# A change to a kernel

A Trainium2 kernel in Tile. Each change is traced through the code before it is run; then its result is given, and at the end why.

## The inputs

From the reference program:

~~~python
D_MODEL = 1024
BATCH = 1
SEQ = 1024
DEPTH = 2
CHUNK = 64
N_LEFT_CHUNKS = 8
BAND = (N_LEFT_CHUNKS + 1) * CHUNK
HEAD_DIM = 64
N_HEADS_A = 8
N_HEADS_B = 8
A_W = N_HEADS_A * HEAD_DIM
B_W = N_HEADS_B * HEAD_DIM
MIX_W = A_W + B_W
REL_CLIP = 256
Q_BLOCK = 128
LRU_WIDTH = D_MODEL
LRU_BLOCKS = 4
LRU_BLOCK_W = LRU_WIDTH // LRU_BLOCKS
CONV_WIDTH = 4
LRU_C = 8.0
D_FF = -(-(8 * D_MODEL) // (3 * 256)) * 256
RMS_EPS = 1e-6
N_ATTN_LAYERS = (DEPTH + 1) // 2
N_REC_LAYERS = DEPTH // 2
kernel_name = "hybrid_chunked_sb_rglru_trunk"
_drawn_inputs = setup_inputs
def setup_inputs(seed: int = 0) -> dict:
    key = jax.random.key(seed)
    ks = jax.random.split(key, 24)
    f32 = jnp.float32
    def nrm(k, shape, fan_in):
        return jax.random.normal(k, shape, f32) * (fan_in ** -0.5)
    def gain(k, shape):
        return 1.0 + 0.05 * jax.random.normal(k, shape, f32)
    u = jax.random.uniform(ks[12], (N_REC_LAYERS, LRU_WIDTH), f32, 0.9, 0.999)
    base = u ** (1.0 / LRU_C)
    lam = jnp.log(base) - jnp.log1p(-base)
    return {
        'x': jax.random.normal(ks[0], (BATCH, SEQ, D_MODEL), f32),
        'attn_w_in': nrm(ks[1], (N_ATTN_LAYERS, D_MODEL, 3 * MIX_W), D_MODEL),
        'attn_rel_bias': 0.2 * jax.random.normal(ks[2], (N_ATTN_LAYERS, N_HEADS_A, 2 * REL_CLIP + 1), f32),
        'attn_w_out': nrm(ks[3], (N_ATTN_LAYERS, MIX_W, D_MODEL), MIX_W),
        'rg_w_in': nrm(ks[4], (N_REC_LAYERS, D_MODEL, 2 * LRU_WIDTH), D_MODEL),
        'rg_conv_w': nrm(ks[5], (N_REC_LAYERS, CONV_WIDTH, 1, LRU_WIDTH), CONV_WIDTH),
        'rg_conv_b': 0.01 * jax.random.normal(ks[6], (N_REC_LAYERS, LRU_WIDTH), f32),
        'rg_w_a': nrm(ks[7], (N_REC_LAYERS, LRU_BLOCKS, LRU_BLOCK_W, LRU_BLOCK_W), LRU_BLOCK_W),
        'rg_b_a': 0.01 * jax.random.normal(ks[8], (N_REC_LAYERS, LRU_BLOCKS, LRU_BLOCK_W), f32),
        'rg_w_i': nrm(ks[9], (N_REC_LAYERS, LRU_BLOCKS, LRU_BLOCK_W, LRU_BLOCK_W), LRU_BLOCK_W),
        'rg_b_i': 0.01 * jax.random.normal(ks[10], (N_REC_LAYERS, LRU_BLOCKS, LRU_BLOCK_W), f32),
        'rg_lambda': lam,
        'rg_w_out': nrm(ks[11], (N_REC_LAYERS, LRU_WIDTH, D_MODEL), LRU_WIDTH),
        'norm_mix_pre': gain(ks[13], (DEPTH, D_MODEL)),
        'norm_mix_post': gain(ks[14], (DEPTH, D_MODEL)),
        'norm_ffn_pre': gain(ks[15], (DEPTH, D_MODEL)),
        'norm_ffn_post': gain(ks[16], (DEPTH, D_MODEL)),
        'ffn_w_gate': nrm(ks[17], (DEPTH, D_MODEL, D_FF), D_MODEL),
        'ffn_w_up': nrm(ks[18], (DEPTH, D_MODEL, D_FF), D_MODEL),
        'ffn_w_down': nrm(ks[19], (DEPTH, D_FF, D_MODEL), D_FF),
    }
def setup_inputs(seed=0):
    import zlib
    import numpy as np
    out = dict(_drawn_inputs(seed))
    spreads = {}
    factors = {'rg_b_a': 50.485, 'rg_b_i': 28.122}
    for name, (base, spread) in spreads.items():
        noise = np.random.default_rng([zlib.crc32(name.encode()), seed]).standard_normal(out[name].shape)
        drawn = base * np.exp(spread * noise) if base else spread * noise
        out[name] = __import__('jax').numpy.asarray(drawn.astype(out[name].dtype))
    for name, factor in factors.items():
        out[name] = (out[name] * factor).astype(out[name].dtype)
    return out
~~~

## The kernel

This version passes the check below. Parts that the changes do not touch are left out, as marked.

~~~python
from contextlib import ExitStack, contextmanager, nullcontext
import concourse.bass as bass
import concourse.tile as tile
from concourse import mybir
from concourse.masks import make_identity
from concourse._compat import with_exitstack
F32 = mybir.dt.float32
F32R = mybir.dt.float32r
BF16 = mybir.dt.bfloat16
AF = mybir.ActivationFunctionType
ALU = mybir.AluOpType
PSUM = bass.MemoryType.PSUM
P = 128
S = 1024
D = 1024
KT = D // P
HALF = 512
NT = S // P
FF = 2816
NF = FF // P
EPS = 1e-6
BIG = 1e30
class HiddenT:
    def __init__(self, trunk, pool):
        self.nc = trunk.nc
        self.half = [tuple(pool.tile([P, KT, HALF], F32R, tag="hT", bufs=4, name=trunk.uid("hT"))
                           for _ in range(2)) for _ in range(2)]
    def take(self, t, pst, scratch, pool):
        nc = self.nc
        tok = slice((t % 4) * P, (t % 4) * P + P)
        hh, hl = (h[:, :, tok] for h in self.half[t // 4])
        for q, ps in enumerate(pst):
            hi = hh[:, 4 * q:4 * q + 4]
            self.last = nc.scalar.copy(hi, ps).ins
            nc.vector.tensor_tensor(hl[:, 4 * q:4 * q + 4], ps, hi.bitcast(F32), op=ALU.subtract)
class HiddenS:
    GROUPS = ((0, 2), (2, 1), (3, 4))
    def __init__(self, trunk, pool):
        self.nc, self.uid = trunk.nc, trunk.uid
        self.g = [[pool.tile([P, n, 4, 512], F32R, tag=f"b{i}{z}", name=trunk.uid("hS"))
                   for z in range(2)] for i, (_, n) in enumerate(self.GROUPS)]
        self.f = {}
    def op(self, i, z, kt):
        for (i0, n), g in zip(self.GROUPS, self.g):
            if i0 <= i < i0 + n:
                return g[z][:, i - i0, kt, :]
    def take(self, t, ps, scratch, pool):
        nc = self.nc
        cols = slice((t % 4) * P, (t % 4) * P + P)
        def new(tag, bufs):
            return pool.tile([P, 2, 4, P], F32, tag=tag, bufs=bufs, name=self.uid(tag))
        def cast(o, x):
            self.last = nc.scalar.copy(o, x).ins
        def sub(o, x, y):
            nc.vector.tensor_tensor(o, x, y, op=ALU.subtract)
        def split(h, l, src):
            cast(h, src)
            sub(l, src, h.bitcast(F32))
        b0, b1, b2 = self.g
        if t < 4:
            f = self.f[t] = new("f", 2)
            for q in range(2):
                split(b0[0][:, q, :, cols], b0[1][:, q, :, cols], ps[q])
                cast(f[:, q], ps[q])
            return
        b12, b22 = ps
        f, e = self.f[t - 4], new("e", 1)
        cast(e[:, 1], b12)
        sub(f[:, 0], b12, f[:, 0])
        split(b1[0][:, 0, :, cols], b1[1][:, 0, :, cols], b22)
        sub(e[:, 1], b22, e[:, 1])
        sub(e[:, 0], b22, f[:, 0])
        sub(f[:, 1], f[:, 1], e[:, 0])
        for src, i in ((e, slice(1, 3)), (f, slice(0, 4, 3))):
            split(b2[0][:, i, :, cols], b2[1][:, i, :, cols], src)
class Trunk:
    def __init__(self, ctx, tc, io):
        self.ctx, self.tc, self.nc, self.io = ctx, tc, tc.nc, io
        nc = self.nc
        self.const = ctx.enter_context(tc.tile_pool(name="const", bufs=1))
        self.main = ctx.enter_context(tc.tile_pool(name="main", bufs=1))
        self.dram = ctx.enter_context(
            tc.tile_pool(name="dram", bufs=1, space=bass.MemoryType.DRAM))
        c = self.const
        self.ident = c.tile([P, P], F32, name="ident")
        make_identity(nc, self.ident)
        self.neghalf = c.tile([P, 1], F32, name="neghalf")
        nc.vector.memset(self.neghalf, -0.5)
        self.zero = c.tile([P, 1], F32, name="zero")
        nc.vector.memset(self.zero, 0.0)
        self.gcol = c.tile([P, 3, KT], F32, name="gcol")
# ... lines 92 to 94 left out
    def pool(self, name, side="left"):
        with self.tc.tile_pool(name=name, bufs=1, side=side, reuse_waits="tile") as p:
            yield p
    def uid(self, s):
        self.n += 1
        return f"{s}{self.n}"
    def split(self, src, a, b, gain=None):
        nc, m = self.nc, self.main
        raw = m.tile([P, 1024], F32, tag="raw", bufs=3, name=self.uid("raw"))
        nc.sync.dma_start(raw.rearrange("p (a b) -> p a b", a=a), src)
        if gain is not None:
            v = raw.rearrange("p (a b) -> p a b", a=a)
            nc.vector.tensor_tensor(v, v, gain.rearrange("p (a o) -> p a o", o=1).to_broadcast([P, a, b]),
                                    op=ALU.mult)
        hi = m.tile([P, 1024], F32R, tag="w", bufs=8, name=self.uid("whi"))
        lo = m.tile([P, 1024], F32R, tag="w", bufs=8, name=self.uid("wlo"))
        nc.scalar.copy(hi, raw)
        nc.vector.tensor_tensor(lo, raw, hi.bitcast(F32), op=ALU.subtract)
        return (hi.rearrange("p (a b) -> p a b", a=a),
                lo.rearrange("p (a b) -> p a b", a=a))
    def proj_T(self, ps, w, cols, hT, half):
        nc = self.nc
        wh, wl = w
        hh, hl = hT.half[half]
        for kt in range(KT):
            nc.tensor.matmul(ps, wh[:, kt, cols], hh[:, kt, :], start=kt == 0, stop=False)
            nc.tensor.matmul(ps, wh[:, kt, cols], hl[:, kt, :], start=False, stop=False)
            nc.tensor.matmul(ps, wl[:, kt, cols], hh[:, kt, :], start=False, stop=kt == KT - 1)
    def rstd(self, pool, parts, junk):
        nc = self.nc
        rs = pool.tile([P, 1], F32, tag="rs", bufs=4, name=self.uid("rs"))
        ss = [pool.tile([P, 1], F32, tag="ss", bufs=4, name=self.uid("ss")) for _ in parts]
        for p, o in zip(parts, ss):
            nc.scalar.activation(junk, p, AF.Square, accum_out=o)
        if len(parts) == 2:
            nc.gpsimd.tensor_tensor(ss[0], ss[0], ss[1], op=ALU.add)
        nc.gpsimd.tensor_scalar(rs, ss[0], 1.0 / D, EPS, op0=ALU.mult, op1=ALU.add)
        nc.gpsimd.tensor_tensor(rs, rs, self.neghalf, op=ALU.pow)
        return rs
    def gain(self, pool, tag, vec, bufs=1):
        g = pool.tile([P, D], F32, tag=tag, bufs=bufs, name=self.uid("g"))
        self.load(g, vec.rearrange("(o d) -> o d", o=1).to_broadcast([P, D]))
        return g
    def load(self, dst, src):
        if self.mark is None:
            return self.nc.sync.dma_start(dst, src)
        with self.tc.issue_after(self.mark):
            return self.nc.sync.dma_start(dst, src)
    def pre_norm(self, pool, x, h, g, sink, t, psum):
        nc = self.nc
        rs = self.rstd(pool, [x], h)
        if g is None:
            nc.scalar.activation(h, x, AF.Copy, scale=rs)
        else:
            nc.vector.scalar_tensor_tensor(h, x, rs, g, op0=ALU.mult, op1=ALU.mult)
        pst = []
        for q in range(2):
            ps = psum()
            for j in range(4):
                kt = 4 * q + j
                nc.tensor.transpose(ps[:, j * P:(j + 1) * P], h[:, kt * P:(kt + 1) * P], self.ident)
            pst.append(ps.rearrange("p (a b) -> p a b", a=4))
        sink.take(t, pst, h, pool)
    def post_norm(self, ms, mg, x_src, x_dst, t, gpost, sink, pool, g=None):
        nc = self.nc
        x = pool.tile([P, D], F32, tag="nx", bufs=2, name=self.uid("x"))
        self.load(x, x_src[t * P:(t + 1) * P, :])
        junk = pool.tile([P, D // len(ms)], BF16, tag="junk", bufs=1, name=self.uid("junk"))
        if mg is ms[0][1]:
            rs = self.rstd(pool, [m for _, m in ms], junk)
        for c, m in ms:
            nc.vector.tensor_tensor(mg[:, c], m, gpost[:, c], op=ALU.mult)
        if mg is not ms[0][1]:
            rs = self.rstd(pool, [m for _, m in ms], junk)
        nc.vector.scalar_tensor_tensor(x, mg, rs, x, op0=ALU.mult, op1=ALU.add)
        nc.sync.dma_start(x_dst[t * P:(t + 1) * P, :], x)
        if sink is not None:
            self.pre_norm(pool, x, mg, g, sink, t, self.psum_t)
    def attention(self, x_src, w_in, bias_t, o_dst, hT):
        nc, tc = self.nc, self.tc
        with ExitStack() as ctx:
            ap = ctx.enter_context(tc.tile_pool(name="att", bufs=1, reuse_waits="tile"))
            prp = ctx.enter_context(tc.tile_pool(name="attproj", bufs=1, space=PSUM, reuse_waits="tile"))
            pp = ctx.enter_context(tc.tile_pool(name="attp", bufs=1, space=PSUM, reuse_waits="tile"))
            def w_cols(c0, n):
                return w_in[:, c0:c0 + n].rearrange("(k p) c -> p k c", p=P)
            vbase = [1024, 1280, 2560, 2816]
            def v_weights(grp):
                wv = w_cols(vbase[grp], 256)
                return [self.split(wv[:, 4 * j:4 * j + 4, :], 4, 256) for j in range(2)]
            def v_tile(grp, w, vt, t2):
                ps = prp.tile([P, 512], F32, tag="proj", bufs=2, name=self.uid("psv"))
# ... lines 187 to 200 left out
            def v_alloc():
                return [ap.tile([P, NT, P], F32, tag="v", bufs=3, name=self.uid("v")) for _ in range(2)]
            def project(p):
                qb, kb = (p * P, 512 + p * P) if p < 4 else (1536 + (p - 4) * P, 2048 + (p - 4) * P)
                st = [[ap.tile([P, S], F32R, tag="st", bufs=12, name=self.uid("st"))
                       for _ in range(3)] for _ in range(2)]
                for which, c0 in ((0, qb), (1, kb)):
                    w = self.split(w_cols(c0, P), KT, P)
                    for half in range(2):
                        ps = prp.tile([P, 512], F32, tag="proj", bufs=2, name=self.uid("psq"))
# ... lines 211 to 227 left out
            def attend(p, st, vt):
                bias = [None, None]
                if p < 4:
                    for h in range(2):
                        b = ap.tile([P, 640], F32, tag="bias", bufs=2, name=self.uid("bias"))
# ... lines 233 to 237 left out
                for i in range(NT):
# ... lines 239 to 241 left out
                    if i % 4 == 0:
                        ops = pp.tile([P, 512], F32, tag="o", bufs=1, name=self.uid("pso"))
# ... lines 244 to 246 left out
                    for h in range(2):
                        qs, k1, k2 = st[h]
                        q = qs[:, i * P:(i + 1) * P]
                        if p < 4 and h == 1:
                            pr = ap.tile([P, 640], F32, tag="nata", bufs=3, name=self.uid("pr"))
                        else:
                            pr = ap.tile([P, 1024], F32, tag="nat", bufs=4, name=self.uid("pr"))
                        if p < 4:
                            mn = [ap.tile([P, 1], F32, tag="mn", bufs=8, name=self.uid("mn")) for _ in range(n_c)]
                            sm = ap.tile([P, 1], F32, tag="sm", bufs=4, name=self.uid("sm"))
                        for c in range(n_c):
                            if p == seq[-1] and h == 1:
                                sc = prp.tile([P, 512], F32, tag="proj", bufs=2, name=self.uid("sc"))[:, :w]
                            else:
                                sc = pp.tile([P, 512], F32, tag="sc", bufs=3, name=self.uid("sc"))[:, :w]
# ... lines 262 to 291 left out
                    for b0 in range(0, len(blocks), 4):
                        bl = blocks[b0:b0 + 4]
                        tr = pp.tile([P, 512], F32, tag="tr", bufs=2, name=self.uid("tr"))
                        pt = ap.tile([P, 512], F32, tag="pt", bufs=3, name=self.uid("pt"))
# ... lines 296 to 309 left out
                    if i % 4 == 3:
                        ob = ap.tile([P, 512], F32, tag="ob", bufs=1, name=self.uid("ob"))
# ... lines 312 to 316 left out
            for t in range(NT):
                x = ap.tile([P, D], F32, tag="st", bufs=12, name=self.uid("x0"))
# ... lines 319 to 323 left out
            for t, x in enumerate(xt):
                h = ap.tile([P, D], F32, tag="st", bufs=12, name=self.uid("h0"))
                with tc.issue_after(hT.last) if t == 1 else nullcontext():
                    self.pre_norm(ap, x, h, g, hT, t,
                                  lambda: pp.tile([P, 512], F32, tag="tr", bufs=2, name=self.uid("pst")))
# ... lines 329 to 341 left out
    def psum(self):
        return self.pp.tile([P, 512], F32, tag="mm", bufs=6, name=self.uid("ps"))
    def psum_t(self):
        return self.pp.tile([P, 512], F32, tag="tr", bufs=2, name=self.uid("pst"))
    def out_product(self, ap, aT, w, x_src, x_dst, gpost_v, g_v, sink, kts):
        nc = self.nc
        wv = [w[kt * P:(kt + 1) * P, :].rearrange("p (a b) -> p a b", a=2) for kt in range(KT)]
        def act(kt, ts, a):
            i = 0
            while i < len(ts):
                n = 1
                while i + n < len(ts) and ts[i + n] == ts[i] + n:
                    n += 1
                nc.sync.dma_start(a[:, i * P:(i + n) * P], aT[kt][:, ts[i] * P:(ts[i] + n) * P])
                i += n
            return a
        def matmuls(ps, passes, first, last):
            for n in range(2):
                for i, (x, y) in enumerate(passes):
                    nc.tensor.matmul(ps[n], x, y[:, n, :], start=first and i == 0,
                                     stop=last and i == len(passes) - 1)
        def norm(t, ps):
            mg = ap.tile([P, D], F32, tag="mg", bufs=2, name=self.uid("mg"))
            ms = [(slice(i * 512, (i + 1) * 512), p) for i, p in enumerate(ps)]
            self.post_norm(ms, mg, x_src, x_dst, t, gpost, sink, ap, g)
        gpost = g = None
        bufs = {"act": 2, "ah": 3, "al": 3}
        for ts in ((0, 1, 4), (2, 3, 5)):
            pst = [[self.psum() for _ in range(2)] for _ in range(3)]
            for kt in kts:
                if g is None and kt == kts[0]:
                    first = self.apool.tile([P, 3, 384], F32, tag="first", name=self.uid("first"))
                    a, ah, al = first[:, 0], first[:, 1].bitcast(F32R), first[:, 2].bitcast(F32R)
                else:
                    a, ah, al = (ap.tile([P, 384], F32 if n == "act" else F32R, tag=n, bufs=bufs[n], name=self.uid(n))
                                 for n in bufs)
                act(kt, ts, a)
                wh, wl = self.split(wv[kt], 2, 512)
                nc.scalar.copy(ah, a)
                nc.vector.tensor_tensor(al, a, ah.bitcast(F32), op=ALU.subtract)
                for t in range(3):
                    tok = slice(t * P, (t + 1) * P)
                    matmuls(pst[t], [(ah[:, tok], wh), (ah[:, tok], wl), (al[:, tok], wh)],
                            kt == kts[0], kt == kts[-1])
            if g is None:
                gpost = self.gain(ap, "gpost", gpost_v)
                g = self.gain(self.apool, "first", g_v)
            for i in ((0, 1, 2) if ts[0] == 0 else (0, 2, 1)):
                norm(ts[i], pst[i])
        rows, acts = [], []
        for i, kt in enumerate(kts):
            raw = self.main.tile([P, 2, 512], F32, tag="w", bufs=8, name=self.uid("raw"))
            nc.sync.dma_start(raw, wv[kt])
            rows.append(raw)
            n = ("ah", "al", "act")[i % 3]
            acts.append(act(kt, (6, 7), ap.tile([P, 384], F32, tag=n, bufs=bufs[n], name=self.uid("act"))[:, :2 * P]))
        for t in range(2):
            ps = [self.psum() for _ in range(2)]
            for i in range(KT):
                matmuls(ps, [(acts[i][:, t * P:(t + 1) * P], rows[i])], i == 0, i == KT - 1)
            norm(6 + t, ps)
    def gate_up(self, ap, hS, wg, wu, gO):
        nc, tt = self.nc, self.nc.vector.tensor_tensor
        n_op = [0]
        def operand(src):
            pool, tag, bufs = (self.main, "w", 8) if n_op[0] % 14 < 8 else (ap, "w2", 6)
            n_op[0] += 1
            t = pool.tile([P, 2, 4, P], F32R, tag=tag, bufs=bufs, name=self.uid("q"))
            self.last = nc.scalar.copy(t[:, 0], src).ins
            tt(t[:, 1], src, t[:, 0].bitcast(F32), op=ALU.subtract)
            return t
        def raw():
            return self.main.tile([P, 2, 4, P], F32, tag="raw", bufs=3, name=self.uid("raw"))
        def rows(w, k, c0, n):
            return w[k * 512:(k + 1) * 512, c0:c0 + n].rearrange("(k p) c -> p k c", p=P)
        def product(a, i):
            ps = self.psum()
            for kt in range(4):
                bh, bl = hS.op(i, 0, kt), hS.op(i, 1, kt)
                nc.tensor.matmul(ps, a[:, 0, kt, :], bh, start=kt == 0, stop=False)
                nc.tensor.matmul(ps, a[:, 0, kt, :], bl, start=False, stop=False)
                nc.tensor.matmul(ps, a[:, 1, kt, :], bh, start=False, stop=kt == 3)
            return ps
        def begin(w, j):
            r = raw()
            for k in range(2):
                nc.sync.dma_start(r[:, k], rows(w, k, j * 256, P))
            a11, a12 = operand(r[:, 0]), operand(r[:, 1])
            return product(a11, 0), product(a12, 1)
        def sums(p1, p2):
            c = [ap.tile([P, 512], F32, tag="c", bufs=11, name=self.uid("c")) for _ in range(4)]
            nc.scalar.copy(c[1], p1)
            tt(c[0], p2, c[1], op=ALU.add)
            return c
        def blocks(w, j, begun=None, after=None):
            a = []
            for k in range(2):
                r = raw().rearrange("p z k c -> p (z k c)").rearrange("p (k c) -> p k c", k=4)
                nc.sync.dma_start(r, rows(w, k, j * 256, 256))
                a.append(r)
            a11, a21 = a[0][:, :, 0:P], a[0][:, :, P:256]
            a12, a22 = a[1][:, :, 0:P], a[1][:, :, P:256]
            with self.tc.issue_after(after) if after else nullcontext():
                if begun is None:
                    begun = [product(operand(a11), 0), None]
                    begun[1] = product(operand(a12), 1)
                q = {}
                q["A22"] = operand(a22)
                tt(a22, a21, a22, op=ALU.add)
                tt(a21, a11, a21, op=ALU.subtract)
                tt(a11, a22, a11, op=ALU.subtract)
                q["S2"] = operand(a11)
                q["S3"] = operand(a21)
                q["S1"] = operand(a22)
                tt(a12, a12, a11, op=ALU.subtract)
                q["S4"] = operand(a12)
            c = sums(*begun) if len(begun) == 2 else begun
            _, u2, u3, c22 = c
            tt(u2, product(q["S2"], 4), u2, op=ALU.add)
            tt(u3, product(q["S3"], 5), u2, op=ALU.add)
            p5 = product(q["S1"], 3)
            tt(u2, p5, u2, op=ALU.add)
            tt(c22, p5, u3, op=ALU.add)
            tt(u2, product(q["S4"], 2), u2, op=ALU.add)
            tt(u3, product(q["A22"], 6), u3, op=ALU.add)
            return c
        begun = {}
        for i in range(4):
            w, j = (wg, wu)[i % 2], i // 2
            begun[i] = begin(w, j)
            if i < 2:
                begun[i] = sums(*begun[i])
        for j in range(NF // 2):
            cg = blocks(wg, j, begun.get(2 * j))
            for o in cg:
                nc.scalar.activation(o, o, AF.Silu)
            cu = blocks(wu, j, begun.get(2 * j + 1), hS.last if j == 0 else None)
            for o, u in zip(cg, cu):
                tt(o, u, o, op=ALU.mult)
            a11, a21, a12, a22 = cg
            s1, s2, s4, _ = cu
            tt(s1, a21, a22, op=ALU.add)
            tt(a21, a11, a21, op=ALU.subtract)
            tt(s2, s1, a11, op=ALU.subtract)
            tt(s4, a12, s2, op=ALU.subtract)
            for name, o in (("A11", a11), ("S2", s2), ("S3", a21), ("S1", s1), ("A22", a22),
                            ("S4", s4), ("A12", a12)):
                nc.sync.dma_start(gO[name][:, j] if name == "A12" else gO[name][j], o)
    def down(self, l, gO, x_src, x_dst, make_sink):
        nc, io = self.nc, self.io
        w = io["ffn_w_down"][l]
        NP = NF // 2
        tt = nc.vector.tensor_tensor
        def block(j, row, c0=0, n=D):
            return w[(2 * j + row) * P:(2 * j + row + 1) * P, c0:c0 + n]
        def split(pool, tag, bufs, src):
            t = pool.tile([P, 2, 512], F32R, tag=tag, bufs=bufs, name=self.uid("o"))
            nc.scalar.copy(t[:, 0], src)
            tt(t[:, 1], src, t[:, 0].bitcast(F32), op=ALU.subtract)
            return t
        def matmuls(ps, a, b, first, last):
            nc.tensor.matmul(ps, a[0], b[:, 0], start=first, stop=False)
            nc.tensor.matmul(ps, a[0], b[:, 1], start=False, stop=False)
            nc.tensor.matmul(ps, a[1], b[:, 0], start=False, stop=last)
        def product(operands, first=0):
            ps = [self.psum() for _ in range(4)]
            js = [*range(first, NP), *range(first)]
            for j in js:
                a, b = operands(j)
                for t in range(4):
                    tok = slice(t * P, (t + 1) * P)
                    matmuls(ps[t], (a[:, 0, tok], a[:, 1, tok]), b, j == js[0], j == js[-1])
            return ps
        main = self.main
        with self.pool(f"d{l}") as ap:
            m1, m2 = ([ap.tile([P, D], F32, tag="m", bufs=8, name=self.uid("m")) for _ in range(4)]
                      for _ in range(2))
            lo, hi = slice(0, 512), slice(512, D)
            with self.pool(f"da{l}", "right") as da:
                ts = [da.tile([P, 3, 512], F32, tag="t", bufs=NP, name=self.uid("t")) for _ in range(NP)]
                n_op = [0]
                def sp(src):
                    n_op[0] += 1
                    return split(*((ap, "wb", 4) if n_op[0] % 3 == 0 else (main, "w", 8)), src)
                def fetch(name, j, src=None):
                    r = main.tile([P, 2, 512], F32, tag="raw", bufs=3, name=self.uid("raw"))
                    self.mark = nc.sync.dma_start(r[:, 0], gO[name][j]).ins
                    if src is not None:
                        nc.sync.dma_start(r[:, 1], src)
                    return r[:, 0], r[:, 1]
                def rest(j):
                    self.load(ts[j][:, 0:2], block(j, 0).rearrange("p (a b) -> p a b", a=2))
                    tt(ts[j][:, 1], ts[j][:, 1], ts[j][:, 0], op=ALU.subtract)
                def p1(j):
                    a, b = fetch("A11", j, block(j, 0, 0, 512) if j < 4 else None)
                    if j >= 4:
                        b = ts[j][:, 0]
                        rest(j)
                    return sp(a), sp(b)
                def p6(j):
                    a, b22 = fetch("S2", j, block(j, 1, 512, 512))
                    tt(ts[j][:, 2], b22, ts[j][:, 1], op=ALU.subtract)
                    if 4 <= j < 8:
                        rest(j - 4)
                    return sp(a), sp(ts[j][:, 2])
                def p7(j):
                    t = ts[j][:, 0]
                    tt(t, ts[j][:, 2], t, op=ALU.subtract)
                    return sp(fetch("S3", j)[0]), sp(t)
                def p5(j):
                    return sp(fetch("S1", j)[0]), sp(ts[j][:, 1])
                def p4(j):
                    a, b21 = fetch("A22", j, block(j, 1, 0, 512))
                    tt(b21, ts[j][:, 2], b21, op=ALU.subtract)
                    return sp(a), sp(b21)
                for m, ps in zip(m1, product(p1)):
                    nc.scalar.copy(m[:, lo], ps)
                for m, ps in zip(m1, product(p6, 4)):
                    tt(m[:, hi], ps, m[:, lo], op=ALU.add)
                gpost = self.gain(ap, "gpost", io["norm_ffn_post"][l])
                for m, n, ps in zip(m1, m2, product(p7)):
                    tt(n[:, lo], ps, m[:, hi], op=ALU.add)
                for m, n, ps in zip(m1, m2, product(p5)):
                    tt(m[:, hi], ps, m[:, hi], op=ALU.add)
                    tt(n[:, hi], ps, n[:, lo], op=ALU.add)
                for n, ps in zip(m2, product(p4)):
                    tt(n[:, lo], n[:, lo], ps, op=ALU.subtract)
            with make_sink() as sink:
                def norm(r, a, m):
                    ms, mg = [(slice(0, D), m)], m
                    if r == 0 and sink is None:
                        ms = [(c, m[:, c]) for c in (hi, lo)]
                        mg = ap.tile([P, D], F32, tag="mg", bufs=1, name=self.uid("mg"))
                    self.post_norm(ms, mg, x_src, x_dst, 4 * r + a, gpost, sink, ap)
                for a in range(4):
                    norm(1, a, m2[a])
                def p3(j):
                    r = main.tile([P, 2, 512], F32, tag="raw", bufs=3, name=self.uid("raw"))
                    nc.sync.dma_start(r[:, 0], gO["S4"][j])
                    nc.sync.dma_start(r[:, 1], block(j, 1, 512, 512))
                    return split(main, "w", 8, r[:, 0]), split(ap, "wb", 4, r[:, 1])
                for m, ps in zip(m1, product(p3)):
                    tt(m[:, hi], ps, m[:, hi], op=ALU.add)
                b21 = []
                for j in range(NP):
                    if j % 2 == 0:
                        r = main.tile([P, 2, 512], F32, tag="raw", bufs=3, name=self.uid("raw"))
                    nc.sync.dma_start(r[:, j % 2], block(j, 1, 0, 512))
                    b21.append(split(*((main, "w", 8) if j < 6 else (ap, "wc", 5)), r[:, j % 2]))
                for a in range(4):
                    ops = []
                    for j in range(0, NP, 4):
                        n = min(4, NP - j)
                        r = ap.tile([P, 4, P], F32, tag="act", bufs=2, name=self.uid("act"))[:, :n]
                        self.load(r, gO["A12"][:, j:j + n, a * P:(a + 1) * P])
                        t = ap.tile([P, 2, 4, P], F32R, tag="wb", bufs=4, name=self.uid("o"))
# ... lines 598 to 606 left out
    def recurrent(self, ap, hT, yT):
        nc, io = self.nc, self.io
        w_in = io["rg_w_in"]
        ys = []
        cols = ap.tile([P, KT, 8], F32, name="cols")
        nc.sync.dma_start(cols, io["rg_cols"].rearrange("(k p) c -> p k c", p=P))
        lam = cols[:, :, 7]
        sp = ap.tile([P, KT], F32, name="sp")
        e1 = ap.tile([P, KT], F32, name="e1")
        ap.tile([P, KT], F32, name="edge_rg")
        l1 = ap.tile([P, KT], F32, name="l1")
        nc.scalar.activation(e1, lam, AF.Abs)
        nc.scalar.activation(e1, e1, AF.Exp, scale=-1.0)
# ... lines 620 to 625 left out
        psum = self.psum
        def w_load(c0):
            return self.split(w_in[:, c0:c0 + P].rearrange("(k p) c -> p k c", p=P), KT, P, self.gcol[:, 2])
        def act(*a, **k):
            with self.tc.issue_after(self.last) if self.last else nullcontext():
                self.last = nc.scalar.activation(*a, **k).ins
        self.last = None
        def tmp(z):
            return ap.tile([P, S], F32, tag="ri", bufs=5, name=self.uid("ri"))
        xcs = {}
        def xr(cs):
            ws = {c: w_load(1024 + c * P) for c in cs}
            carry = {c: ap.tile([P, 3], F32, tag="carry", bufs=4, name=self.uid("carry")) for c in cs}
            for c in cs:
                xcs[c] = [ap.tile([P, S], F32, tag="xc", bufs=3, name=self.uid("xc"))]
            for half in range(2):
                for c in cs:
                    xc = xcs[c][0]
                    xh, xl = [ap.tile([P, HALF], F32R, tag="xh", bufs=11, name=self.uid("xh"))
# ... lines 645 to 665 left out
        def gates(b):
# ... lines 667 to 692 left out
            for jt in range(2):
                c = 2 * b + jt
                r, i, a = ri[c, 0], ri[c, 1], xcs[c][0]
                a2 = ap.tile([P, S], F32, tag="y", bufs=8, name=self.uid("y"))
# ... lines 697 to 702 left out
        def gp(c):
            w = w_load(c * P)
            for half in range(2):
                hs = slice(half * HALF, (half + 1) * HALF)
                ps = psum()
                self.proj_T(ps, w, slice(0, P), hT, half)
                t = ap.tile([P, 512], F32, tag="gt", bufs=1, name=self.uid("gt"))
                act(t, ps, AF.Gelu_apprx_tanh)
                nc.vector.tensor_tensor(ys[c][:, hs], ys[c][:, hs], t, op=ALU.mult)
            nc.sync.dma_start(yT[c], ys[c])
# ... lines 713 to 723 left out
    def run(self, out, stop=None):
        io, tc, nc, ctx = self.io, self.tc, self.nc, self.ctx
        x = io["x"]
        oT = [self.dram.tile([P, S], F32, name=f"oT{p}") for p in range(8)]
        yT = [self.dram.tile([P, S], F32, name=f"yT{c}") for c in range(KT)]
        xs = [self.dram.tile([S, D], F32, name=f"xs{i}") for i in range(3)] + [out]
        if stop is not None:
            xs[stop] = out
        pool = self.pool
        ctx.enter_context(tc.tile_pool(name="edge", bufs=1, side="right")).tile([P, 48], F32, name="edge")
        with pool("h0", "right") as hp:
            self.attention(x, io["attn_w_in"], io["bias_t"], oT, HiddenT(self, hp))
        self.pp = ctx.enter_context(tc.tile_pool(name="pp", bufs=1, space=PSUM, reuse_waits="tile"))
        def ffn(l, hS):
            gO = {n: [self.dram.tile([P, 512], F32, name=f"g{n}_{l}_{j}") for j in range(NF // 2)]
                  for n in ("A11", "S2", "S3", "S1", "A22", "S4")}
            gO["A12"] = self.dram.tile([P, NF // 2, 512], F32, name=f"gA12_{l}")
            with pool(f"f{l}") as ap:
                self.gate_up(ap, hS, io["ffn_w_gate"][l], io["ffn_w_up"][l], gO)
            return gO
        self.apool = ctx.enter_context(tc.tile_pool(name="first", bufs=1, side="right", reuse_waits="tile"))
        nc.sync.dma_start(self.gcol, io["gcol"])
        with pool("s0") as sp:
            hS = HiddenS(self, sp)
            with pool("o0", "right") as ap:
                self.out_product(ap, oT,
                                 io["attn_w_out"], x, xs[0], io["norm_mix_post"][0],
                                 io["norm_ffn_pre"][0], hS, [4, 5, 6, 7, 0, 1, 2, 3])
            if stop == 0:
                return
            gO = ffn(0, hS)
        with ExitStack() as c:
            sinks = []
            @contextmanager
            def sink():
                sinks.append(HiddenT(self, c.enter_context(pool("h1", "right"))))
                yield sinks[0]
            self.down(0, gO, xs[0], xs[1], sink)
            if stop == 1:
                return
            with pool("rg") as ap:
                self.recurrent(ap, sinks[0], yT)
        with pool("s1") as sp:
            hS = HiddenS(self, sp)
            with pool("o2", "right") as ap:
                self.out_product(ap, yT,
                                 io["rg_w_out"], xs[1], xs[2], io["norm_mix_post"][1],
                                 io["norm_ffn_pre"][1], hS, list(range(KT)))
            if stop == 2:
                return
            gO = ffn(1, hS)
        self.down(1, gO, xs[2], xs[3], nullcontext)
@with_exitstack
def trunk_kernel(ctx: ExitStack, tc: tile.TileContext, io, out, stop=None):
    Trunk(ctx, tc, io).run(out, stop)
def layout(inputs):
    import numpy as np
    a = {k: np.ascontiguousarray(v) for k, v in inputs.items()}
    o = {"x": a["x"][0], "attn_w_in": a["attn_w_in"][0], "attn_w_out": a["attn_w_out"][0],
         "rg_w_in": a["rg_w_in"][0], "rg_w_out": a["rg_w_out"][0]}
    idx = np.clip(768 + np.arange(P)[:, None] - np.arange(640)[None, :], 0, 512)
    o["bias_t"] = a["attn_rel_bias"][0][:, idx]
    o["rg_cols"] = np.concatenate(
        [a["rg_conv_w"][0, :, 0, :].T, a["rg_conv_b"][0][:, None], a["rg_b_a"][0].reshape(D, 1),
         a["rg_b_i"][0].reshape(D, 1), a["rg_lambda"][0][:, None]], axis=1)
    o["rg_w_ai"] = np.stack([a["rg_w_a"][0], a["rg_w_i"][0]], axis=1)
    o["gcol"] = np.concatenate([a["norm_ffn_pre"], a["norm_mix_pre"][1:]]).reshape(3, KT, P).transpose(2, 0, 1)
    for n in ("norm_mix_pre", "norm_mix_post", "norm_ffn_pre", "norm_ffn_post", "ffn_w_gate", "ffn_w_up", "ffn_w_down"):
        o[n] = a[n]
    return {k: np.ascontiguousarray(v) for k, v in o.items()}
def kernel(**inputs):
    import concourse.bacc as _bacc
    import concourse.tile as _tile
    from concourse import mybir as _mybir
    from concourse.bass_utils import run_bass_kernel_spmd as _run
    nc = _bacc.Bacc("TRN2", target_bir_lowering=False, num_devices=1)
    arrays, io = {}, {}
    for name, a in layout(inputs).items():
        arrays[f"in_{name}_dram"] = a
        io[name] = nc.dram_tensor(f"in_{name}_dram", a.shape, _mybir.dt.from_np(a.dtype), kind="ExternalInput").ap()
    out = nc.dram_tensor("out_0_dram", (S, D), F32, kind="ExternalOutput").ap()
    with _tile.TileContext(nc, schedule_with_timeline_sim=True) as tc:
        trunk_kernel(tc, io, out)
    r = _run(nc, [arrays], core_ids=[0])
    return r.results[0]["out_0_dram"].reshape(1, S, D)
~~~

## The check

Each version is built for the chip and then run in the instruction-level simulator with its race detector on. The run must end, and the outputs must be finite and agree with the reference within bounds. A version can fail by a data race, a semaphore race, a deadlock, NaN or inf, wrong values, a read of memory that it has not written, or a refusal by the build. The simulator fills memory that was never written with NaN and refuses most reads of bytes that still belong to an earlier tile. Tile gives a tile its slot at its first write; tiles of one tag take their slots in the order in which the code first writes them, while other ready work may be reordered; a deadlock over slots is found when the kernel is built.

## Change 1, to the kernel above

~~~diff
--- before.py
+++ after.py
@@ -57,14 +57,15 @@
             cast(h, src)
             sub(l, src, h.bitcast(F32))
         b0, b1, b2 = self.g
-        if t < 4:
-            f = self.f[t] = new("f", 2)
+        if t >= 4:
+            f = self.f[t - 4] = new("f", 1) if t == 7 else (
+                b2[(t - 4) // 2][:, t % 2 * 2:t % 2 * 2 + 2, :, 3 * P:].bitcast(F32))
             for q in range(2):
                 split(b0[0][:, q, :, cols], b0[1][:, q, :, cols], ps[q])
                 cast(f[:, q], ps[q])
             return
         b12, b22 = ps
-        f, e = self.f[t - 4], new("e", 1)
+        f, e = self.f[t], new("e", 1)
         cast(e[:, 1], b12)
         sub(f[:, 0], b12, f[:, 0])
         split(b1[0][:, 0, :, cols], b1[1][:, 0, :, cols], b22)
@@ -155,7 +156,7 @@
                 nc.tensor.transpose(ps[:, j * P:(j + 1) * P], h[:, kt * P:(kt + 1) * P], self.ident)
             pst.append(ps.rearrange("p (a b) -> p a b", a=4))
         sink.take(t, pst, h, pool)
-    def post_norm(self, ms, mg, x_src, x_dst, t, gpost, sink, pool, g=None):
+    def post_norm(self, ms, mg, x_src, x_dst, t, gpost, sink, pool):
         nc = self.nc
         x = pool.tile([P, D], F32, tag="nx", bufs=2, name=self.uid("x"))
         self.load(x, x_src[t * P:(t + 1) * P, :])
@@ -169,7 +170,7 @@
         nc.vector.scalar_tensor_tensor(x, mg, rs, x, op0=ALU.mult, op1=ALU.add)
         nc.sync.dma_start(x_dst[t * P:(t + 1) * P, :], x)
         if sink is not None:
-            self.pre_norm(pool, x, mg, g, sink, t, self.psum_t)
+            self.pre_norm(pool, x, mg, None, sink, t, self.psum_t)
     def attention(self, x_src, w_in, bias_t, o_dst, hT):
         nc, tc = self.nc, self.tc
         with ExitStack() as ctx:
@@ -343,7 +344,7 @@
         return self.pp.tile([P, 512], F32, tag="mm", bufs=6, name=self.uid("ps"))
     def psum_t(self):
         return self.pp.tile([P, 512], F32, tag="tr", bufs=2, name=self.uid("pst"))
-    def out_product(self, ap, aT, w, x_src, x_dst, gpost_v, g_v, sink, kts):
+    def out_product(self, ap, aT, w, x_src, x_dst, gpost_v, sink, kts):
         nc = self.nc
         wv = [w[kt * P:(kt + 1) * P, :].rearrange("p (a b) -> p a b", a=2) for kt in range(KT)]
         def act(kt, ts, a):
@@ -361,15 +362,15 @@
                     nc.tensor.matmul(ps[n], x, y[:, n, :], start=first and i == 0,
                                      stop=last and i == len(passes) - 1)
         def norm(t, ps):
-            mg = ap.tile([P, D], F32, tag="mg", bufs=2, name=self.uid("mg"))
+            mg = ap.tile([P, D], F32, tag="mg", bufs=3, name=self.uid("mg"))
             ms = [(slice(i * 512, (i + 1) * 512), p) for i, p in enumerate(ps)]
-            self.post_norm(ms, mg, x_src, x_dst, t, gpost, sink, ap, g)
-        gpost = g = None
+            self.post_norm(ms, mg, x_src, x_dst, t, gpost, sink, ap)
+        gpost = None
         bufs = {"act": 2, "ah": 3, "al": 3}
-        for ts in ((0, 1, 4), (2, 3, 5)):
+        for ts in ((4, 5, 0), (6, 7, 1)):
             pst = [[self.psum() for _ in range(2)] for _ in range(3)]
             for kt in kts:
-                if g is None and kt == kts[0]:
+                if gpost is None and kt == kts[0]:
                     first = self.apool.tile([P, 3, 384], F32, tag="first", name=self.uid("first"))
                     a, ah, al = first[:, 0], first[:, 1].bitcast(F32R), first[:, 2].bitcast(F32R)
                 else:
@@ -383,37 +384,47 @@
                     tok = slice(t * P, (t + 1) * P)
                     matmuls(pst[t], [(ah[:, tok], wh), (ah[:, tok], wl), (al[:, tok], wh)],
                             kt == kts[0], kt == kts[-1])
-            if g is None:
+            if gpost is None:
                 gpost = self.gain(ap, "gpost", gpost_v)
-                g = self.gain(self.apool, "first", g_v)
-            for i in ((0, 1, 2) if ts[0] == 0 else (0, 2, 1)):
-                norm(ts[i], pst[i])
+            for t, ps in zip(ts, pst):
+                norm(t, ps)
         rows, acts = [], []
         for i, kt in enumerate(kts):
             raw = self.main.tile([P, 2, 512], F32, tag="w", bufs=8, name=self.uid("raw"))
             nc.sync.dma_start(raw, wv[kt])
             rows.append(raw)
             n = ("ah", "al", "act")[i % 3]
-            acts.append(act(kt, (6, 7), ap.tile([P, 384], F32, tag=n, bufs=bufs[n], name=self.uid("act"))[:, :2 * P]))
+            acts.append(act(kt, (2, 3), ap.tile([P, 384], F32, tag=n, bufs=bufs[n], name=self.uid("act"))[:, :2 * P]))
         for t in range(2):
             ps = [self.psum() for _ in range(2)]
             for i in range(KT):
                 matmuls(ps, [(acts[i][:, t * P:(t + 1) * P], rows[i])], i == 0, i == KT - 1)
-            norm(6 + t, ps)
-    def gate_up(self, ap, hS, wg, wu, gO):
+            norm(2 + t, ps)
+    def gate_up(self, ap, hS, wg, wu, gain, gO):
         nc, tt = self.nc, self.nc.vector.tensor_tensor
+        rings = [("w", 8)] * 8 + [("w2", 6)] * 6
         n_op = [0]
-        def operand(src):
-            pool, tag, bufs = (self.main, "w", 8) if n_op[0] % 14 < 8 else (ap, "w2", 6)
+        def operand(src, scaled=True):
+            tag, bufs = rings[n_op[0] % 14]
             n_op[0] += 1
-            t = pool.tile([P, 2, 4, P], F32R, tag=tag, bufs=bufs, name=self.uid("q"))
-            self.last = nc.scalar.copy(t[:, 0], src).ins
-            tt(t[:, 1], src, t[:, 0].bitcast(F32), op=ALU.subtract)
+            t = (self.main if tag == "w" else ap).tile([P, 2, 4, P], F32R, tag=tag, bufs=bufs, name=self.uid("q"))
+            if scaled:
+                nc.scalar.copy(t[:, 0], src)
+                tt(t[:, 1], src, t[:, 0].bitcast(F32), op=ALU.subtract)
+            else:
+                src, k0 = src
+                for k in range(4):
+                    g = gain[:, k0 + k:k0 + k + 1]
+                    nc.scalar.activation(t[:, 0, k], src[:, k], AF.Copy, scale=g)
+                    nc.vector.scalar_tensor_tensor(t[:, 1, k], src[:, k], g, t[:, 0, k].bitcast(F32),
+                                                   op0=ALU.mult, op1=ALU.subtract)
             return t
-        def raw():
-            return self.main.tile([P, 2, 4, P], F32, tag="raw", bufs=3, name=self.uid("raw"))
-        def rows(w, k, c0, n):
-            return w[k * 512:(k + 1) * 512, c0:c0 + n].rearrange("(k p) c -> p k c", p=P)
+        def raw(w, k, c0, n, into=None):
+            src = w[k * 512:(k + 1) * 512, c0:c0 + n].rearrange("(k p) c -> p k c", p=P)
+            if into is None:
+                into = self.main.tile([P, 4, n], F32, tag="raw", bufs=3, name=self.uid("raw"))
+            nc.sync.dma_start(into, src)
+            return into
         def product(a, i):
             ps = self.psum()
             for kt in range(4):
@@ -423,59 +434,62 @@
                 nc.tensor.matmul(ps, a[:, 1, kt, :], bh, start=False, stop=kt == 3)
             return ps
         def begin(w, j):
-            r = raw()
+            r = self.main.tile([P, 2, 4, P], F32, tag="raw", bufs=3, name=self.uid("raw"))
+            a = [operand((raw(w, k, j * 256, P, r[:, k]), 4 * k), False) for k in range(2)]
+            return product(a[0], 0), product(a[1], 1)
+        def blocks(w, j, begun, silu, after=None):
+            a = [raw(w, k, j * 256, 256) for k in range(2)]
             for k in range(2):
-                nc.sync.dma_start(r[:, k], rows(w, k, j * 256, P))
-            a11, a12 = operand(r[:, 0]), operand(r[:, 1])
-            return product(a11, 0), product(a12, 1)
-        def sums(p1, p2):
-            c = [ap.tile([P, 512], F32, tag="c", bufs=11, name=self.uid("c")) for _ in range(4)]
-            nc.scalar.copy(c[1], p1)
-            tt(c[0], p2, c[1], op=ALU.add)
-            return c
-        def blocks(w, j, begun=None, after=None):
-            a = []
-            for k in range(2):
-                r = raw().rearrange("p z k c -> p (z k c)").rearrange("p (k c) -> p k c", k=4)
-                nc.sync.dma_start(r, rows(w, k, j * 256, 256))
-                a.append(r)
+                with self.tc.issue_after(after) if after else nullcontext():
+                    for i in range(4):
+                        nc.scalar.activation(a[k][:, i], a[k][:, i], AF.Copy, scale=gain[:, 4 * k + i:4 * k + i + 1])
             a11, a21 = a[0][:, :, 0:P], a[0][:, :, P:256]
             a12, a22 = a[1][:, :, 0:P], a[1][:, :, P:256]
-            with self.tc.issue_after(after) if after else nullcontext():
-                if begun is None:
-                    begun = [product(operand(a11), 0), None]
-                    begun[1] = product(operand(a12), 1)
-                q = {}
-                q["A22"] = operand(a22)
-                tt(a22, a21, a22, op=ALU.add)
-                tt(a21, a11, a21, op=ALU.subtract)
-                tt(a11, a22, a11, op=ALU.subtract)
-                q["S2"] = operand(a11)
-                q["S3"] = operand(a21)
-                q["S1"] = operand(a22)
-                tt(a12, a12, a11, op=ALU.subtract)
-                q["S4"] = operand(a12)
-            c = sums(*begun) if len(begun) == 2 else begun
-            _, u2, u3, c22 = c
-            tt(u2, product(q["S2"], 4), u2, op=ALU.add)
+            q = {}
+            if begun is None:
+                q["A11"] = operand(a11)
+                q["A12"] = operand(a12)
+            q["A22"] = operand(a22)
+            tt(a22, a21, a22, op=ALU.add)
+            tt(a21, a11, a21, op=ALU.subtract)
+            tt(a11, a22, a11, op=ALU.subtract)
+            q["S2"] = operand(a11)
+            q["S3"] = operand(a21)
+            q["S1"] = operand(a22)
+            tt(a12, a12, a11, op=ALU.subtract)
+            q["S4"] = operand(a12)
+            c = [ap.tile([P, 512], F32, tag="c", bufs=11, name=self.uid("c")) for _ in range(4)]
+            c11, u2, u3, c22 = c
+            if begun is None:
+                begun = product(q["A11"], 0), product(q["A12"], 1)
+            if isinstance(begun, tuple):
+                nc.scalar.copy(u2, begun[0])
+                tt(c11, begun[1], u2, op=ALU.add)
+                p1, sum = u2, c11
+            else:
+                p1, sum = begun[:, 0], begun[:, 1]
+            tt(u2, product(q["S2"], 4), p1, op=ALU.add)
             tt(u3, product(q["S3"], 5), u2, op=ALU.add)
             p5 = product(q["S1"], 3)
             tt(u2, p5, u2, op=ALU.add)
             tt(c22, p5, u3, op=ALU.add)
             tt(u2, product(q["S4"], 2), u2, op=ALU.add)
             tt(u3, product(q["A22"], 6), u3, op=ALU.add)
+            if silu:
+                for o, x in zip(c, (sum, u2, u3, c22)):
+                    nc.scalar.activation(o, x, AF.Silu)
             return c
-        begun = {}
-        for i in range(4):
-            w, j = (wg, wu)[i % 2], i // 2
-            begun[i] = begin(w, j)
-            if i < 2:
-                begun[i] = sums(*begun[i])
+        begun = [begin((wg, wu)[i % 2], i // 2) for i in range(2)]
+        first = self.main.tile([P, 2, 512], F32, tag="w", bufs=8, name=self.uid("first"))
+        nc.scalar.copy(first[:, 0], begun[0][0])
+        tt(first[:, 1], begun[0][1], first[:, 0], op=ALU.add)
+        begun[0] = first
+        begun += [begin((wg, wu)[i % 2], 1) for i in range(2)]
+        n_op[0] = 8
         for j in range(NF // 2):
-            cg = blocks(wg, j, begun.get(2 * j))
-            for o in cg:
-                nc.scalar.activation(o, o, AF.Silu)
-            cu = blocks(wu, j, begun.get(2 * j + 1), hS.last if j == 0 else None)
+            b = begun[2 * j:2 * j + 2] if j < 2 else (None, None)
+            cg = blocks(wg, j, b[0], True)
+            cu = blocks(wu, j, b[1], False, hS.last if j == 0 else None)
             for o, u in zip(cg, cu):
                 tt(o, u, o, op=ALU.mult)
             a11, a21, a12, a22 = cg
@@ -572,7 +586,7 @@
                     if r == 0 and sink is None:
                         ms = [(c, m[:, c]) for c in (hi, lo)]
                         mg = ap.tile([P, D], F32, tag="mg", bufs=1, name=self.uid("mg"))
-                    self.post_norm(ms, mg, x_src, x_dst, 4 * r + a, gpost, sink, ap)
+                    self.post_norm(ms, mg, x_src, x_dst, 4 * (1 - r) + a, gpost, sink, ap)
                 for a in range(4):
                     norm(1, a, m2[a])
                 def p3(j):
@@ -739,7 +753,7 @@
                   for n in ("A11", "S2", "S3", "S1", "A22", "S4")}
             gO["A12"] = self.dram.tile([P, NF // 2, 512], F32, name=f"gA12_{l}")
             with pool(f"f{l}") as ap:
-                self.gate_up(ap, hS, io["ffn_w_gate"][l], io["ffn_w_up"][l], gO)
+                self.gate_up(ap, hS, io["ffn_w_gate"][l], io["ffn_w_up"][l], self.gcol[:, l], gO)
             return gO
         self.apool = ctx.enter_context(tc.tile_pool(name="first", bufs=1, side="right", reuse_waits="tile"))
         nc.sync.dma_start(self.gcol, io["gcol"])
@@ -748,7 +762,7 @@
             with pool("o0", "right") as ap:
                 self.out_product(ap, oT,
                                  io["attn_w_out"], x, xs[0], io["norm_mix_post"][0],
-                                 io["norm_ffn_pre"][0], hS, [4, 5, 6, 7, 0, 1, 2, 3])
+                                 hS, [4, 5, 6, 7, 0, 1, 2, 3])
             if stop == 0:
                 return
             gO = ffn(0, hS)
@@ -768,7 +782,7 @@
             with pool("o2", "right") as ap:
                 self.out_product(ap, yT,
                                  io["rg_w_out"], xs[1], xs[2], io["norm_mix_post"][1],
-                                 io["norm_ffn_pre"][1], hS, list(range(KT)))
+                                 hS, list(range(KT)))
             if stop == 2:
                 return
             gO = ffn(1, hS)
@@ -788,7 +802,7 @@
          a["rg_b_i"][0].reshape(D, 1), a["rg_lambda"][0][:, None]], axis=1)
     o["rg_w_ai"] = np.stack([a["rg_w_a"][0], a["rg_w_i"][0]], axis=1)
     o["gcol"] = np.concatenate([a["norm_ffn_pre"], a["norm_mix_pre"][1:]]).reshape(3, KT, P).transpose(2, 0, 1)
-    for n in ("norm_mix_pre", "norm_mix_post", "norm_ffn_pre", "norm_ffn_post", "ffn_w_gate", "ffn_w_up", "ffn_w_down"):
+    for n in ("norm_mix_pre", "norm_mix_post", "norm_ffn_post", "ffn_w_gate", "ffn_w_up", "ffn_w_down"):
         o[n] = a[n]
     return {k: np.ascontiguousarray(v) for k, v in o.items()}
 def kernel(**inputs):
~~~

### Trace

1. Hunks, in order.
 - `HiddenS.take`: the first-column branch moves from `t < 4` to `t >= 4`. `f` for t = 4..6 becomes a view of `b2`, and tag "f" drops to one slot.
 - `post_norm`/`pre_norm`: the gain `g` disappears from the post-norm path, so `None` is passed.
 - `out_product`: `g_v` is dropped, "mg" goes from 2 to 3 slots, the groups become (4,5,0) and (6,7,1), and the tail becomes (2,3).
 - `gate_up`: the gain column is folded into the weights. `operand` gets `scaled`; `raw`, `begin` and `blocks` are rewritten; `sums` is removed; a tile `first` is added in tag "w"; `begun` becomes a list.
 - `down`: the row tile becomes `4 * (1 - r) + a`.
 - `run`/`layout`: `self.gcol[:, l]` is passed and input `norm_ffn_pre` is removed.

2. `take`: does every f exist before its use, and does `b2` lose it early? Norms run 4, 5, 0, 6, 7, 1, 2, 3.
 - t=4 puts f[0] in `b2[0][:, 0:2, :, 384:512]`, t=5 puts f[1] in `b2[0][:, 2:4, :, 384:512]`, and t=6 puts f[2] in `b2[1][:, 0:2, :, 384:512]`. t=7 takes a real tile for f[3].
 - take(0) reads f[0], set at t=4; take(1) reads f[1], set at t=5; take(2) and take(3) read f[2] and f[3].
 - The `cols` of t = 0, 1, 2 end at 128, 256 and 384, so only take(3) writes columns 384:512 as its `cols`. It comes last in code, and its own f is outside `b2`. The overwrite is a same-tile dependency that Tile orders.
 - All of columns 384:512 of `b2` are rewritten as F32R by the two `split` calls over i = 1:3 and 0:4:3, so no matmul meets the F32 leftovers.
 - Slices have a partition dim and three free dims, as the destination slices already had. Whether a builder check objects to F32 writes inside an F32R tile is not decided by a printed line.

3. Half swap: do results land on the right tokens? `b0` now holds tokens 512..1023, so the first column of the product is the upper half. In `down`, m1 (r=0) is that column, and `4 * (1 - 0) + a` gives tiles 4..7; m2 (r=1) gives tiles 0..3. These agree. The r=0 `norm` calls are in left-out lines of `down`, but they pass through the printed `norm`. `HiddenT.take` indexes by t alone.

4. Gain: who writes the scale columns, and do rows match? `gcol` is [P, 3, KT], loaded by `nc.sync.dma_start(self.gcol, io["gcol"])` before either out_product. Entry [p, l, kt] is `norm_ffn_pre[l, kt*128+p]`. Weight rows in `raw` are k*512 + i*128 + p and use column 4*k+i, which is that row. In `begin`, k0 = 4*k matches too. The [P,1] SBUF scale is a form the Trainium skill gives for ACTIVATE, and a pointer scalar is allowed on VectorE.

5. `out_product` sizes: "mg" grows by one [P,1024] F32 tile (4096 bytes) while "f" shrinks by one [P,2,4,128] F32 tile (4096 bytes), in the same pool; net zero. `act` on (4,5,0) copies a run of 256 columns and then 128, filling 384; (6,7,1) does the same, and (2,3) fills 256. `gpost` is set before the first `norm`. Three token tiles times two halves take six "mm" banks, and each is read by its own norm, which needs only "tr" banks besides. This part closes.

6. `begin` in `gate_up`: how many "mm" banks stay held? `psum()` declares `tag="mm", bufs=6`. Number the tiles of gate_up in order:
 - The first list runs `begin` twice: T1, T2 (wg, j=0) and T3, T4 (wu, j=0).
 - `nc.scalar.copy(first[:, 0], begun[0][0])` and `tt(first[:, 1], begun[0][1], ...)` read T1 and T2, freeing two slots.
 - `begun += [begin((wg, wu)[i % 2], 1) for i in range(2)]` makes T5, T6 (wg, j=1) in the two remaining slots and T7, T8 (wu, j=1) in the slots of T1 and T2.
 - Still unread: T3 to T8, six tiles in six slots.
 The version before also ran four begins, but summed the first two (`if i < 2: begun[i] = sums(*begun[i])`), leaving four tiles held and two slots free. The new code sums only one.

7. What does the first `blocks` need? `blocks(wg, 0, first, True)`: `first` is not a tuple, so `p1, sum = begun[:, 0], begun[:, 1]`. The first product is in `tt(u2, product(q["S2"], 4), p1, op=ALU.add)`: tile T9. It needs a slot, and the next to come free is one of T3..T8.

8. Who reads T3 to T8? T3 and T4 are read only in `blocks(wu, 0, begun[1], ...)` by `nc.scalar.copy(u2, begun[0])` and `tt(c11, begun[1], u2, op=ALU.add)`. T5..T8 are read at j=1, later still. Can the scheduler pull that copy forward, since T3 is complete? Its output u2 is a tile of tag "c" of the wu call, and this is its first write. Tag "c" has 11 slots, so space is not the obstacle. Order is: tiles of one tag are first written in code order, and the wg call's four "c" tiles come earlier.

9. When are the wg call's "c" tiles first written? u2 is first written by the `tt` that reads T9. u3 needs the S3 product, c22 needs p5 and u3, and c11 is first written by the Silu loop `for o, x in zip(c, (sum, u2, u3, c22))` after those. No first write of the wg call's tag "c" precedes T9: the old `sums` wrote c[1] and c[0] at once, while the new path leaves the sums in `first`. So the wu copy waits for the wg u2, which waits for T9, which waits for a slot that only the wu copy and add, or j=1, release.

10. Could some other line break the ring? Nothing else reads T3..T8: between the begins and the wg products stand only weight DMAs, scalings, the `tt` sums and differences of the raw blocks, and `operand` calls, in tags "raw", "w" and "w2". The "tr" banks are a different tag. `issue_after(hS.last)` adds only later edges, on the wu block. The cycle uses no timing, so it exists on every schedule.

11. Remaining places, briefly. `n_op[0] = 8` sends the next six operands to "w2". `first` occupies a "w" slot until the wg block reads it. Neither removes the cycle.

12. Weighing: the half swap, the `b2` scratch and the gain fold hold together on the printed lines; the F32 view of `b2` is a small unsettled risk of refusal. The PSUM count is certain: six "mm" slots held by tiles whose readers stand behind the seventh request. The forecast is a deadlock over slots, found at build.

Verdict before the run: it deadlocks (chance of passing: 5 in 100).

### Result

The version deadlocked.

~~~text
DeadlockException: Deadlock detected!
Tile ps1304_6811 (needed by I-6812, InstMatmult from kernel.py::432) is waiting for a slot of tag 'mm' of pool 'pp' (bufs=6); all of that tag's slots are held by ps1280_6653, ps1281_6666, ps1286_6703, ps1287_6716, ps1291_6750, ps1292_6763.
Tile q1330_7033 (needed by I-7034, InstTensorCopy from kernel.py::412) is waiting for a slot of tag 'w' of pool 'main' (bufs=8); all of that tag's slots are held by first1282_6679, q1312_6904, q1313_6907, q1314_6910, q1315_6914, q1327_7021, q1328_7027, q1329_7030.
Tile q1331_7037 (needed by I-7038, InstTensorCopy from kernel.py::412) is waiting for a slot of tag 'w2' of pool 'f0' (bufs=6); all of that tag's slots are held by q1295_6788, q1296_6794, q1297_6797, q1298_6800, q1299_6804, q1311_6898.
Tile raw1357_7244 (needed by I-7245, InstDMACopy from kernel.py::426) is waiting for a slot of tag 'raw' of pool 'main' (bufs=3); all of that tag's slots are held by raw1326_7011, raw1341_7121, raw1342_7123.
If the tiles on a line above must be live at the same time, raise bufs= for their tag or give some of them another tag.
  line 819, in kernel: with _tile.TileContext(nc, schedule_with_timeline_sim=True) as tc:
~~~

## Trying a fix

Steps 6 to 9 found it: `ps1304_6811` is T9, and the six holders of `mm`, `ps1280_6653` to `ps1292_6763`, are T3 to T8. The wu pair of j=0 must be summed early like the wg pair; `c11` then needs its own copy, since no Silu writes it.

~~~diff
--- before.py
+++ after.py
@@ -469,4 +469,6 @@
             else:
                 p1, sum = begun[:, 0], begun[:, 1]
+                if not silu:
+                    nc.scalar.copy(c11, sum)
             tt(u2, product(q["S2"], 4), p1, op=ALU.add)
             tt(u3, product(q["S3"], 5), u2, op=ALU.add)
@@ -480,9 +482,11 @@
                     nc.scalar.activation(o, x, AF.Silu)
             return c
-        begun = [begin((wg, wu)[i % 2], i // 2) for i in range(2)]
-        first = self.main.tile([P, 2, 512], F32, tag="w", bufs=8, name=self.uid("first"))
-        nc.scalar.copy(first[:, 0], begun[0][0])
-        tt(first[:, 1], begun[0][1], first[:, 0], op=ALU.add)
-        begun[0] = first
+        begun = []
+        for w in (wg, wu):
+            p1, p2 = begin(w, 0)
+            first = self.main.tile([P, 2, 512], F32, tag="w", bufs=8, name=self.uid("first"))
+            nc.scalar.copy(first[:, 0], p1)
+            tt(first[:, 1], p2, first[:, 0], op=ALU.add)
+            begun.append(first)
         begun += [begin((wg, wu)[i % 2], 1) for i in range(2)]
         n_op[0] = 8
~~~

Only T5 to T8 stay held, so two `mm` slots serve the products of j=0. The second sum holds one more `w` slot until the wu block reads it; that block writes four `w` operands, and eight slots suffice. Tag `c` needs eight of eleven for j=0, and no pool grows. The larger remaining risk is a fault that the deadlock hid, such as a refusal of the F32 view of `b2`. Chance of passing: 77 in 100.

The patched version was refused by the build.

~~~text
DOES NOT COMPILE: [INTERNAL_ERROR] [NCC_INLA001] Unhandled exception with message: === BIR verification failed ===
Reason: Instruction output is consumed by FP32r matmult I-6815 but is not rounded to FP32r
Instruction: I-5897
Opcode: TensorCopy
Instruction Source: (TensorCopy: I-5897)Source Kernel "kernel:"File "kernel.py",line 53
Output index: 0
Argument AP:
Access Pattern: [[8192,128],[512,4],[1,128]]
Offset: 384
Memory Location: {hS1058_5604}@SB<0,111392>(128x32768)#Internal DebugInfo: <hS1058_5604||[128, 4, 4, 512]>
[cut]
~~~

### A second try, on top of the first

The deadlock is gone, and a refusal that it hid now shows. I-5897, a TensorCopy at line 53 of `kernel.py`, writes `hS1058_5604`, a [128, 4, 4, 512] tile, at offset 384. That is `cast(f[:, q], ps[q])` into the bitcast view `3 * P:` of `b2`. The output is F32, but FP32r matmul I-6815 reads that tile, and the verifier does not count the later rewrite. The rest of the message is cut. Rounding `f` would lose bits that the subtractions need, so `f` needs plain tiles. In the order 4, 5, 0, 6, 7, 1 three of them live at once; with 1 before 7, two do. The second slot costs the 4096 bytes that the third `mg` slot took.

~~~diff
--- before.py
+++ after.py
@@ -59,6 +59,5 @@
         b0, b1, b2 = self.g
         if t >= 4:
-            f = self.f[t - 4] = new("f", 1) if t == 7 else (
-                b2[(t - 4) // 2][:, t % 2 * 2:t % 2 * 2 + 2, :, 3 * P:].bitcast(F32))
+            f = self.f[t - 4] = new("f", 2)
             for q in range(2):
                 split(b0[0][:, q, :, cols], b0[1][:, q, :, cols], ps[q])
@@ -363,5 +362,5 @@
                                      stop=last and i == len(passes) - 1)
         def norm(t, ps):
-            mg = ap.tile([P, D], F32, tag="mg", bufs=3, name=self.uid("mg"))
+            mg = ap.tile([P, D], F32, tag="mg", bufs=2, name=self.uid("mg"))
             ms = [(slice(i * 512, (i + 1) * 512), p) for i, p in enumerate(ps)]
             self.post_norm(ms, mg, x_src, x_dst, t, gpost, sink, ap)
@@ -387,6 +386,6 @@
             if gpost is None:
                 gpost = self.gain(ap, "gpost", gpost_v)
-            for t, ps in zip(ts, pst):
-                norm(t, ps)
+            for i in ((0, 1, 2) if ts[0] == 4 else (0, 2, 1)):
+                norm(ts[i], pst[i])
         rows, acts = [], []
         for i, kt in enumerate(kts):
~~~

No printed line then writes F32 into an F32R tile of `hS`. The norms run 4, 5, 0, 6, 1, 7, 2, 3, so `f` of 6 takes the slot freed by `take` of 0, and `f` of 7 the one freed by 1: two slots, no cycle. The pool total equals that of the version before the change. What remains is the folded gain, whose F32R outputs the verifier has yet to accept, and a race or wrong value never reached so far. Chance of passing: 84 in 100.

The patched version passed the check.

The pass confirms that the slot cycle and the refusal are both gone; the patched version was not run on a chip. The patch cures the fault. It gives up the `b2` scratch, the third `mg` slot and the norm order 6, 7, 1, and it keeps the half swap, the folded gain and all four early `begin` calls. Whether two `f` slots would fit beside three of `mg` was not tested.

## Why change 1 failed

The deciding rule is the check's own: tiles of one tag are first written in code order, so a reader that would free a slot cannot run ahead when its output is the first write of a tile whose tag has earlier first writes that wait for the blocked request. The messages name the holders, and this link comes from the rule. Before the change, `sums` wrote two of its four tiles of tag `c`, `c[1]` and `c[0]`, early for each pair of j=0.

The second rule comes from the verifier's refusal: ScalarE copies and VectorE arithmetic into a tile that an FP32r matmul reads must be written rounded to FP32r, and an F32 one is refused even where rounded data replaces it before the matmul. `first` in `out_product` keeps F32 data, loaded by DMA, in `first[:, 0]` beside the F32R parts that its matmuls read, and it passed. The plain `f` tiles had kept that scratch apart.

On a chip. The build stops while the instructions are being ordered, so no program exists and nothing reaches a chip.

The trace in hindsight. The forecast of the trace was right, and steps 6 to 9 decided it: six unread tiles, a seventh request, and the `wu` copy held behind the `wg` block's first writes of tag `c`. Step 2's doubt about F32 writes inside an F32R tile hid behind the deadlock, and the build refused that view as soon as the instructions could be ordered. Step 12 called this a small risk and counted the `b2` scratch among the parts that hold together; the refusal shows that the scratch did not. Step 3 rested partly on left-out lines of `down`; the patched version keeps the half swap and passed, which agrees with it.

To carry over. When a change moves partial sums out of a tag whose first writes used to happen early, or sums fewer of the products begun ahead, count the PSUM tiles still unread at the next request and check whether their readers' outputs are first writes in a tag whose earlier first writes wait for that request. Keep unrounded F32 scratch written by ScalarE or VectorE out of any tile that an FP32r matmul reads, even where it is overwritten in time.
